# A change to a kernel

A Trainium2 kernel in raw Bass. Each change is traced through the code before it is run; then its result is given, and at the end why.

## The inputs

From the reference program:

~~~python
D_MODEL = 1024
BATCH = 1
SEQ = 256
DEPTH = 2
CHUNK = 64
HEAD_DIM = 64
A_HEADS = 8
A_WIDTH = A_HEADS * HEAD_DIM
A_LEFT_CHUNKS = 8
A_BAND = (A_LEFT_CHUNKS + 1) * CHUNK
REL_CLIP = 256
POOL_WINDOWS = (2, 4, 8, 16)
POOL_GROUPS = 4
POOL_GROUP_DIM = 128
B_WIDTH = POOL_GROUPS * POOL_GROUP_DIM
C_HEADS = 4
C_QK_WIDTH = C_HEADS * 2 * HEAD_DIM
C_V_DIM = 2 * HEAD_DIM
C_WIDTH = C_HEADS * C_V_DIM
Q_BLOCK = 128
ROPE_THETA = 500000.0
ROPE_DIM = HEAD_DIM // 4
N_BRANCH = 3
IN_SIZES = [A_WIDTH] * 3 + [B_WIDTH] + [C_QK_WIDTH] * 2 + [C_WIDTH] + [D_MODEL] * N_BRANCH
D_IN = sum(IN_SIZES)
N_EXPERTS = 64
TOP_K = 8
N_GROUPS = 8
TOPK_GROUPS = 4
EXPERT_DIM = 256
ROUTED_SCALE = 2.5
DISPATCH_BLOCK = 128
DN_ALPHA = (2 * DEPTH) ** 0.25
DN_BETA = (8 * DEPTH) ** -0.25
LN_EPS = 1e-5
RMS_EPS = 1e-5
kernel_name = "hybrid_chunk_causal_moe_trunk"
_drawn_inputs = setup_inputs
def setup_inputs(seed: int = 0) -> dict:
    key = jax.random.key(seed)
    ks = jax.random.split(key, 24)
    L, D, E, F = DEPTH, D_MODEL, N_EXPERTS, EXPERT_DIM
    def nrm(k, shape, scale):
        return jax.random.normal(k, shape, jnp.float32) * scale
    return {
        "x": nrm(ks[0], (BATCH, SEQ, D), 1.0),
        "w_in": nrm(ks[1], (L, D, D_IN), D ** -0.5),
        "rel_bias": nrm(ks[2], (L, A_HEADS, 2 * REL_CLIP + 1), 0.2),
        "pool_w": nrm(ks[3], (L, POOL_GROUPS, POOL_GROUP_DIM, POOL_GROUP_DIM), POOL_GROUP_DIM ** -0.5),
        "pool_scale": 1.0 + nrm(ks[4], (L, B_WIDTH), 0.05),
        "lambda_q1": nrm(ks[5], (L, HEAD_DIM), 0.1),
        "lambda_k1": nrm(ks[6], (L, HEAD_DIM), 0.1),
        "lambda_q2": nrm(ks[7], (L, HEAD_DIM), 0.1),
        "lambda_k2": nrm(ks[8], (L, HEAD_DIM), 0.1),
        "subln_g": 1.0 + nrm(ks[9], (L, C_V_DIM), 0.05),
        "w_branch_a": nrm(ks[10], (L, A_WIDTH, D), A_WIDTH ** -0.5),
        "w_branch_b": nrm(ks[11], (L, B_WIDTH, D), B_WIDTH ** -0.5),
        "w_branch_c": nrm(ks[12], (L, C_WIDTH, D), C_WIDTH ** -0.5),
        "w_out": nrm(ks[13], (L, D, D), D ** -0.5 * DN_BETA),
        "ln1_g": 1.0 + nrm(ks[14], (L, D), 0.05),
        "ln1_b": nrm(ks[15], (L, D), 0.02),
        "router_w": nrm(ks[16], (L, D, E), D ** -0.5),
        "router_bias": nrm(ks[17], (L, E), 0.01),
        "expert_w_gate_up": nrm(ks[18], (L, E, D, 2 * F), D ** -0.5),
        "expert_w_down": nrm(ks[19], (L, E, F, D), F ** -0.5 * DN_BETA),
        "shared_w_gate_up": nrm(ks[20], (L, D, 2 * F), D ** -0.5),
        "shared_w_down": nrm(ks[21], (L, F, D), F ** -0.5 * DN_BETA),
        "ln2_g": 1.0 + nrm(ks[22], (L, D), 0.05),
        "ln2_b": nrm(ks[23], (L, D), 0.02),
    }
def setup_inputs(seed=0):
    import zlib
    import numpy as np
    out = dict(_drawn_inputs(seed))
    spreads = {}
    factors = {}
    for name, (base, spread) in spreads.items():
        noise = np.random.default_rng([zlib.crc32(name.encode()), seed]).standard_normal(out[name].shape)
        drawn = base * np.exp(spread * noise) if base else spread * noise
        out[name] = __import__('jax').numpy.asarray(drawn.astype(out[name].dtype))
    for name, factor in factors.items():
        out[name] = (out[name] * factor).astype(out[name].dtype)
    return out
~~~

## The kernel

This version passes the check below. Parts that the changes do not touch are left out, as marked.

~~~python
from contextlib import ExitStack
import concourse.bass as bass
from concourse import mybir
F32 = mybir.dt.float32
BF16 = mybir.dt.bfloat16
I32 = mybir.dt.int32
ALU = mybir.AluOpType
ACT = mybir.ActivationFunctionType
AX = mybir.AxisListType.X
P = 128
D = 1024
KD = D // P
S = 256
TT = S // P
L = 2
CHUNK = 64
WIDTH = 512
KW = WIDTH // P
NE = 64
PAIRS = NE // 2
FE = 256
KF = FE // P
SLOTS = 64
ROUNDS = S // SLOTS
GROUPS = 8
TOPK_GROUPS = 4
ROUTED_SCALE = 2.5
ALPHA = (2 * L) ** 0.25
LN_EPS = 1e-5
RMS_EPS = 1e-5
REL_CLIP = 256
NEG = -1e30
POOL_WINDOWS = (2, 4, 8, 16)
ROPE_THETA = 500000.0
ROPE_DIM = 16
CONST = {}
CONST_COLS = 0
# ... lines 38 to 41 left out
Z_BLOCKS = [("qa", 0), ("ka", 512), ("va", 1024), ("qc", 2048), ("kc", 2560), ("vc", 3072), ("ub", 1536),
            ("ga", 3584), ("ga", 4096), ("gb", 4608), ("gb", 5120), ("gc", 5632), ("gc", 6144)]
BLOCKS = ([("z", b) for b in range(9)] + [("branch", 0)] + [("z", 9), ("z", 10), ("branch", 1)]
          + [("z", 11), ("z", 12), ("branch", 2), ("out", 0), ("out", 1), ("shared_up", 0), ("shared_down", 0)])
NB = len(BLOCKS)
UNITS = 8
def unit(i):
    return i // 4, (i % 4) // 2, i % 2
def plan():
    sc = lambda i: [("scores", i, 0), ("scores", i, 1)]
    tr = lambda i: [("turn", i, j) for j in range(2 if unit(i)[0] == 0 else 1)]
    after = {
        6: sc(0), 7: tr(0) + sc(1), 8: [("pv", 0, 0)] + tr(1) + sc(2) + [("rope", 0, 0), ("rope", 0, 1)],
        9: [("pv", 1, 0)] + tr(2) + sc(3), 10: [("pv", 2, 0)] + tr(3) + [("rope", 1, 0), ("rope", 1, 1)],
        11: [("pv", 3, 0)], 12: sc(4), 13: tr(4) + sc(5), 14: [("pv", 4, 0)] + tr(5) + sc(6),
        15: [("pv", 5, 0)] + tr(6) + sc(7) + [("pool", 0, 0), ("pool", 1, 0)],
        16: [("pv", 6, 0)] + tr(7), 17: [("pv", 7, 0)] + [("branch", 0, j) for j in range(4)],
        18: [("rms", 0, 0), ("rms", 1, 0)],
        21: [("branch", 1, j) for j in range(4)], 25: [("branch", 2, j) for j in range(4)],
    }
    tasks = [("xt", 0, g) for g in range(4)]
    for u in range(2 * len(Z_BLOCKS)):
        tasks.append(("z", u, 0))
        tasks += after.get(u, [])
    return tasks + [("xt", 1, g) for g in range(4)] + [("router", 0, 0), ("shared", 0, 0), ("shared", 1, 0),
                                                       ("rank", 0, 0)]
PLAN = plan()
NT = len(PLAN)
INDEX = {task: n for n, task in enumerate(PLAN)}
RING = 4
LAST_OF_BLOCK = {}
for _n, (_kind, _b) in enumerate(BLOCKS):
    if _kind == "z":
        LAST_OF_BLOCK[_n] = ("z", 2 * _b + 1, 0)
    elif _kind == "branch":
        LAST_OF_BLOCK[_n] = ("branch", _b, 3)
    elif _kind == "shared_up":
        LAST_OF_BLOCK[_n] = ("shared", 1, 0)
BLOCK_OF_Z = {b: n for n, (kind, b) in enumerate(BLOCKS) if kind == "z"}
BLOCK_OF = {(kind, b): n for n, (kind, b) in enumerate(BLOCKS) if kind != "z"}
def build(nc, x, w_in, rel_bias, pool_w, pool_scale, lambda_q1, lambda_k1, lambda_q2, lambda_k2, subln_g,
# ... lines 83 to 85 left out
    with ExitStack() as ctx:
        def sb(name, shape, dt=F32):
            return ctx.enter_context(nc.sbuf_tensor(name, shape, dt))
        def sem(name):
            return ctx.enter_context(nc.semaphore(name))
        ring_w = sb("ring_w", [P, 2, 4096])
        gu_a = sb("gu_a", [P, 2, KD, 2 * FE])
        dn_a = sb("dn_a", [P, 2, KF, D])
        x_tok = sb("x_tok", [P, TT, D])
        x_t = sb("x_t", [P, KD, S])
        cst = sb("cst", [P, CONST_COLS])
        ln_gb = sb("ln_gb", [P, 2, D])
        pool_w_sb = sb("pool_w_sb", [P, L, KW, P])
        pool_s_sb = sb("pool_s_sb", [P, L, KW])
        subln_sb = sb("subln_sb", [P, L])
# ... lines 101 to 105 left out
        nlam = sb("nlam", [P, L])
        lam_sum = sb("lam_sum", [P, L, 2])
# ... lines 108 to 111 left out
        mean_var = sb("mean_var", [P, TT, 2])
        std = sb("std", [P, TT])
        rstd = sb("rstd", [P, TT])
        score = sb("score", [P, TT, NE])
        choice = sb("choice", [P, TT, NE])
        replaced = sb("replaced", [P, TT, NE])
        sel = sb("sel", [P, TT, NE])
        sel_b = sb("sel_b", [P, TT, NE], BF16)
        top = sb("top", [P, TT * GROUPS, 8])
        group_s = sb("group_s", [P, TT, GROUPS])
        beats = sb("beats", [P, TT, GROUPS, GROUPS])
        ties = sb("ties", [P, TT, GROUPS, GROUPS])
        group_r = sb("group_r", [P, TT, GROUPS])
        wsum = sb("wsum", [P, TT])
        count_f = sb("count_f", [P, 1])
        count_i = sb("count_i", [P, L], I32)
        slot_of = sb("slot_of", [P, TT, ROUNDS * NE + 2])
        gate_of = sb("gate_of", [P, TT, ROUNDS * NE + 2])
        arena = sb("arena", [P, 19840])
        def view(at, *shape, dt=F32):
            size = 1
            for n in shape:
                size *= n
            words = size if dt == F32 else size // 2
            v = arena[:, at:at + words]
            if dt != F32:
                v = v.bitcast(dt)
            if len(shape) == 2:
                v = v.rearrange("p (a b) -> p a b", a=shape[0])
            elif len(shape) == 3:
                v = v.rearrange("p (a b c) -> p a b c", a=shape[0], b=shape[1])
            return v
# ... lines 144 to 151 left out
        hid = view(18176, FE)
        hid_t = view(18432, KF, P)
        onehot = view(18688, TT, P, dt=BF16)
        sh_silu = view(18816, KF, S)
        sh_t = view(19328, KF, S)
        gu, dn = [gu_a[:], gu_b], [dn_a[:], dn_b]
        rest = [xe_t, y_sb.rearrange("p (a b) -> p a b", a=KD)]
        qa_t, ka_t, va = view(0, KW, S), view(1024, KW, S), view(2048, TT, WIDTH)
        qc_t, kc_t, vc = view(3072, KW, S), view(4096, KW, S), view(5120, TT, WIDTH)
# ... lines 161 to 166 left out
        sig = view(0, KD, S)
        merged = view(3072, KD, S)
        squares, rms = view(7168, KW, S), view(8192, KW, S)
        lam_in = view(0, L, 4, CHUNK)
        q_t, k_t, v_tok, y_t = [qa_t, qc_t], [ka_t, kc_t], [va, vc], [ya_t, yc_t]
        branch_in = [ya_t, yb_t, yc_t]
        banks = [ctx.enter_context(nc.psum_tensor(f"bank{n}", [P, 512], F32)) for n in range(8)]
        acc = [[banks[2 * t + h] for h in range(2)] for t in range(TT)]
        bank_gather, bank_h, bank_y, bank_t = banks[4:8]
        def const(name):
            a, b = CONST[name]
            return cst[:, a:b]
        ident = const("ident")
        x_in = sem("x_in")
        small_in = sem("small_in")
        bias_in = sem("bias_in")
        ln_in = sem("ln_in")
        block_in = [sem("block_in0"), sem("block_in1")]
# ... lines 185 to 187 left out
        bank_ready = sem("bank_ready")
        bank_free = [sem(f"bank_free{n}") for n in range(RING)]
        setup_done = sem("setup_done")
        setup_pool = sem("setup_pool")
        lam_ready = sem("lam_ready")
        lam_exp = sem("lam_exp")
        bias_masked = sem("bias_masked")
        max_ready = sem("max_ready")
# ... lines 196 to 226 left out
        acc_done = sem("acc_done")
        dve_step = sem("dve_step")
        loads_cleared = sem("loads_cleared")
        def at(l, task):
            n = l * NT + INDEX[task]
            return n, n % RING, n // RING
        def bank(l, task):
            return banks[4 + at(l, task)[1]]
        def wait_task(eng, l, task):
            eng.wait_ge(bank_ready, at(l, task)[0] + 1)
        def wait_evac(eng, l, task):
            _, b, uses = at(l, task)
            eng.wait_ge(bank_free[b], uses + 1)
        def free(ins, l, task):
            ins.then_inc(bank_free[at(l, task)[1]], 1)
        def rounds_of(eng, l):
            eng.wait_ge(count_ready, l + 1)
            most = eng.value_load(count_i[0:1, l:l + 1], min_val=1, max_val=S)
            return eng.snap((most + (SLOTS - 1)) >> 6).with_bounds(min_val=1, max_val=ROUNDS)
        HALVES = PAIRS // 2
        def norm_std(act, l, which):
            for t in range(TT):
                act.wait_ge(var_ready, TT * (2 * l + which) + t + 1)
                nc.scalar.activation(std[:, t:t + 1], mean_var[:, t, 1:2], ACT.Sqrt,
                                     bias=eps[:, 0:1]).then_inc(std_ready, 1)
        block = ctx.enter_context(nc.Block())
        @block.sync
        def _(sp):
            sp.dma_start(x_tok[:], x.rearrange("a (t p) d -> p (a t) d", p=P)).then_inc(x_in, 16)
            sp.dma_start(cst[:], consts).then_inc(x_in, 16)
            def load_block(l, n):
                kind, b = BLOCKS[n]
                slot, before = n % 2, n - 2
                bl = l if before >= 0 else l - 1
                before %= NB
                if bl >= 0:
                    if before in LAST_OF_BLOCK:
                        wait_task(sp, bl, LAST_OF_BLOCK[before])
                    elif BLOCKS[before][0] == "out":
                        sp.wait_ge(h_ready, TT * bl + TT)
                    else:
                        sp.wait_ge(shared_down, bl + 1)
                if kind == "z":
                    c = Z_BLOCKS[b][1]
                    dst = ring_w[:, slot, :].rearrange("p (k n) -> p k n", k=KD)
                    src = w_in[l, :, c:c + WIDTH].rearrange("(p k) n -> p k n", k=KD)
                elif kind == "branch":
                    dst = ring_w[:, slot, :].rearrange("p (k n) -> p k n", k=KW)
                    src = (w_branch_a, w_branch_b, w_branch_c)[b][l].rearrange("(k p) n -> p k n", p=P)
                elif kind == "out":
                    dst = ring_w[:, slot, :].rearrange("p (k n) -> p k n", k=KD)
                    src = w_out[l, :, 512 * b:512 * b + 512].rearrange("(k p) n -> p k n", p=P)
                elif kind == "shared_up":
                    dst = ring_w[:, slot, :]
                    src = shared_w_gate_up[l].rearrange("(p k) n -> p (k n)", k=KD)
                else:
                    dst = ring_w[:, slot, 0:KF * D].rearrange("p (k n) -> p k n", k=KF)
                    src = shared_w_down[l].rearrange("(k p) n -> p k n", p=P)
                sp.dma_start(dst, src).then_inc(block_in[slot], 16)
            def load_pair(l, slot, pair):
                sp.dma_start(gu[slot], expert_w_gate_up[l, bass.ds(2 * pair, 2)]
                             .rearrange("e (p k) n -> p e k n", k=KD)).then_inc(gu_in[slot], 16)
            def load_down(l, slot, pair):
                sp.dma_start(dn[slot], expert_w_down[l, bass.ds(2 * pair, 2)]
                             .rearrange("e (p k) n -> p e k n", k=KF)).then_inc(dn_in[slot], 16)
            start = 0
            for l in range(L):
                load_block(l, 0)
                load_block(l, 1)
                if l:
                    sp.wait_ge(acc_done, l)
                load_pair(l, 0, 0)
                load_down(l, 0, 0)
                for n in range(2, NB - 2):
                    load_block(l, n)
                sp.wait_ge(h_ready, TT * l + TT)
                for n in range(NB - 2, NB):
                    load_block(l, n)
# ... lines 305 to 307 left out
                with sp.Fori(0, rounds * HALVES - 1) as i:
                    done = 2 * (i + start)
                    pair = 2 * ((i + 1) & (HALVES - 1))
                    for slot in range(2):
                        sp.wait_ge(up_done, done + slot + 1)
                        sp.sem_inc(loads_cleared, 1)
                        load_pair(l, slot, pair + slot)
                        sp.wait_ge(y_done, 2 * (done + slot) + 2)
                        sp.sem_inc(loads_cleared, 1)
                        load_down(l, slot, pair + slot)
                start = start + rounds * HALVES
            for t in range(TT):
                sp.wait_ge(ln_done, TT * (2 * L - 1) + t + 1)
                sp.dma_start(out[0, P * t:P * t + P, :], x_tok[:, t, :]).then_inc(out_done, 16)
            sp.wait_ge(out_done, 16 * TT)
        @block.gpsimd
        def _(pool):
            pool.memset(slot_of[:, :, ROUNDS * NE:], -1.0).then_inc(setup_pool, 1)
            pool.memset(gate_of[:, :, ROUNDS * NE:], 0.0).then_inc(setup_pool, 1)
            for l in range(L):
                pool.wait_ge(bias_in, 16 * (l + 1))
                pool.memset(bias_rev[0:CHUNK, :, 0:CHUNK], NEG).then_inc(bias_masked, 1)
                for i in range(UNITS):
                    g = l * UNITS + i
                    branch, qt, _ = unit(i)
                    W = P * (qt + 1)
                    p = probs[i % 2][:, :, 0:W]
                    pool.wait_ge(recip_ready, g + 1)
                    scale = recips[:, i % 2, :].unsqueeze(2).to_broadcast([P, 4, W])
                    ins = pool.tensor_tensor(p, p, scale, ALU.mult)
                    if branch == 0:
                        ins.then_inc(probs_ready, 1)
                    else:
                        ins.then_inc(scaled, 1)
                        pool.wait_ge(scaled, l * 4 + i - 3)
                        pool.tensor_tensor(p[:, 0::2, :], p[:, 0::2, :], p[:, 1::2, :], ALU.add).then_inc(probs_ready, 1)
                for t in range(TT):
                    for n in range(2):
                        k = 3 * TT * l + 3 * t + n
                        pool.wait_ge(part_ready, k + 1)
                        src = x_tok[:, t, :].rearrange("p (q k) -> p k q", k=KD) if n == 0 else rest[t]
                        if n:
                            pool.wait_ge(rest_ready, 2 * TT * l + 2 * t + n)
                        pool.tensor_tensor(rest[t], src, parts[n][:, t], ALU.subtract).then_inc(rest_ready, 1)
                pool.wait_ge(part_ready, 3 * TT * (l + 1))
                pool.memset(y_sb[:, 0:512], 0.0).then_inc(y_ready, 1)
                pool.memset(y_sb[:, 512:D], 0.0).then_inc(y_ready, 1)
                pool.memset(gates_t, 0.0).then_inc(gates_t_ready, 1)
        @block.scalar
        def _(act):
            def load_ln(l, which):
                g, b = ((ln1_g, ln1_b), (ln2_g, ln2_b))[which]
                act.dma_start(ln_gb[:, 0, :], g[l].partition_broadcast(P)).then_inc(ln_in, 16)
                act.dma_start(ln_gb[:, 1, :], b[l].partition_broadcast(P)).then_inc(ln_in, 16)
            def load_bias(l):
                head = 2 * REL_CLIP + 1
                rows = bass.AP(tensor=rel_bias.tensor, offset=rel_bias.offset + l * 8 * head + REL_CLIP - P + 1,
                               ap=[[1, P], [head, 8], [1, S]])
                act.dma_start(bias_rev, rows).then_inc(bias_in, 16)
            smalls = 0
            for l in range(L):
                for n, vec in enumerate((lambda_q1, lambda_k1, lambda_q2, lambda_k2)):
                    act.dma_start(lam_in[:, l, n, :], vec[l].partition_broadcast(P)).then_inc(small_in, 16)
                act.dma_start(rbias_sb[:, l, :], router_bias[l].partition_broadcast(P)).then_inc(small_in, 16)
                act.dma_start(router_sb[:, l], router_w[l].rearrange("(p k) e -> p k e", k=KD)).then_inc(small_in, 16)
                act.dma_start(pool_w_sb[:, l], pool_w[l].rearrange("g c d -> c g d")).then_inc(small_in, 16)
                with nc.allow_non_contiguous_dma(reason="a few hundred words, once"):
                    act.dma_start(pool_s_sb[:, l], pool_scale[l].rearrange("(g p) -> p g", p=P)).then_inc(small_in, 16)
                    act.dma_start(subln_sb[:, l:l + 1], subln_g[l].rearrange("(p a) -> p a", a=1)).then_inc(small_in, 16)
            load_bias(0)
            load_ln(0, 0)
            act.wait_ge(lam_ready, 1)
            nc.scalar.activation(lam_sum[:], lam_sum[:], ACT.Exp).then_inc(lam_exp, 1)
            start = 0
            for l in range(L):
                for task in PLAN:
                    kind, i, j = task
                    b = bank(l, task)
                    if kind == "xt" and j % 2 == 0:
                        wait_task(act, l, task)
                        free(nc.scalar.copy(x_t[:, 2 * j:2 * j + 2, :], b[:].rearrange("p (c n) -> p c n", c=2)),
                             l, task)
                    elif kind == "z":
                        wait_task(act, l, task)
                        name, half = Z_BLOCKS[i // 2][0], i % 2
                        if name in ("ga", "gb", "gc"):
                            v = (i - 14) % 4
                            if name != "ga":
                                wait_evac(act, l, ("branch", 0 if name == "gb" else 1, v))
                            ins = nc.scalar.activation(sig[:, 2 * v:2 * v + 2, :],
                                                       b[:].rearrange("p (c n) -> p c n", c=2), ACT.Exp, scale=-1.0)
                        elif name in ("va", "vc"):
                            ins = nc.scalar.copy((va if name == "va" else vc)[:, half, :], b[:])
                        else:
                            dst = {"qa": qa_t, "ka": ka_t, "qc": qc_t, "kc": kc_t, "ub": ub_t}[name]
                            ins = nc.scalar.copy(dst[:, 2 * half:2 * half + 2, :],
                                                 b[:].rearrange("p (c n) -> p c n", c=2))
                        free(ins, l, task)
                    elif kind == "scores" and j == 1:
                        g, W = l * UNITS + i, P * (unit(i)[1] + 1)
                        act.wait_ge(max_ready, g + 1)
                        for m in range(4):
# ... lines 410 to 442 left out
                def gather_out(n, half):
                    act.wait_ge(gathered, 2 * (n + l) + half + 1)
                    nc.scalar.copy(xe_t[:, 4 * half:4 * half + 4, :],
                                   bank_gather[:].rearrange("p (c n) -> p c n", c=4)).then_inc(xe_ready, 1)
# ... lines 447 to 465 left out
        def _(dve):
            steps = [0]
            def step(ins):
                ins.then_inc(dve_step, 1)
                steps[0] += 1
            def settle():
                dve.wait_ge(dve_step, steps[0])
            v = nc.vector
            dve.wait_ge(x_in, 32)
            v.tensor_copy(before_b[:], const("before")).then_inc(setup_done, 1)
            v.tensor_copy(ones_b[:], const("ones")).then_inc(setup_done, 1)
            v.memset(eps[:, 0:1], LN_EPS).then_inc(setup_done, 1)
            v.memset(eps[:, 1:2], RMS_EPS).then_inc(setup_done, 1)
            dve.wait_ge(small_in, 16 * 9 * L)
            for l in range(L):
                step(v.tensor_tensor(lam_in[:, l, 0::2, :], lam_in[:, l, 0::2, :], lam_in[:, l, 1::2, :], ALU.mult))
                step(v.tensor_scalar(subln_sb[:, l:l + 1], subln_sb[:, l:l + 1], 1.0 - lambda_init[l], None, ALU.mult))
            settle()
            for l in range(L):
                ins = v.tensor_reduce(lam_sum[:, l, :], lam_in[:, l, 0::2, :], AX, ALU.add)
                if l < L - 1:
                    step(ins)
            ins.then_inc(lam_ready, 1)
            dve.wait_ge(lam_exp, 1)
            step(v.tensor_tensor(nlam[:], lam_sum[:, :, 1], lam_sum[:, :, 0], ALU.subtract))
            settle()
            for l in range(L):
                step(v.tensor_scalar(nlam[:, l:l + 1], nlam[:, l:l + 1], -lambda_init[l], None, ALU.add))
            def norm(l, which):
                k = 2 * l + which
                dve.wait_ge(ln_in, 32 * (k + 1))
                for t in range(TT):
                    if which == 0:
                        dve.wait_ge(h_ready, TT * l + t + 1)
                    else:
                        dve.wait_ge(acc_done, l + 1)
                    row = x_tok[:, t, :]
                    for h in range(2):
                        part = x_tok[:, t, 512 * h:512 * h + 512]
                        step(v.scalar_tensor_tensor(out=part, in0=part, scalar=ALPHA, in1=acc[t][h][:],
                                                    op0=ALU.mult, op1=ALU.add))
                    settle()
                    for h in range(2):
                        step(v.bn_stats(stats[:, h, :], x_tok[:, t, 512 * h:512 * h + 512]))
                    settle()
                    v.bn_aggr(mean_var[:, t, :], stats[:].rearrange("p a b -> p (a b)")).then_inc(var_ready, 1)
                    dve.wait_ge(std_ready, TT * k + t + 1)
                    step(v.reciprocal(rstd[:, t:t + 1], std[:, t:t + 1]))
                    settle()
                    step(v.tensor_scalar(row, row, mean_var[:, t, 0:1], rstd[:, t:t + 1], ALU.subtract, ALU.mult))
                    settle()
                    step(v.tensor_tensor(row, row, ln_gb[:, 0, :], ALU.mult))
                    settle()
                    v.tensor_tensor(row, row, ln_gb[:, 1, :], ALU.add).then_inc(ln_done, 1)
# ... lines 520 to 617 left out
            def slots(n, l, col):
                iota = const("iota").unsqueeze(1).unsqueeze(1).to_broadcast([P, TT, 2, SLOTS])
                rank = slot_of[:, :, bass.ds(col, 2)].unsqueeze(3).to_broadcast([P, TT, 2, SLOTS])
                gate = gate_of[:, :, bass.ds(col, 2)].unsqueeze(3).to_broadcast([P, TT, 2, SLOTS])
                hot = onehot.rearrange("p t (e c) -> p t e c", e=2)
                if not isinstance(n, int) or n + l:
                    dve.wait_ge(sg_ready, n + l)
                v.tensor_tensor(hot, rank, iota, ALU.is_equal).then_inc(s_ready, 1)
                dve.wait_ge(s_ready, n + l + 1)
                v.tensor_tensor(gates.rearrange("p t (e c) -> p t e c", e=2), hot, gate, ALU.mult).then_inc(sg_ready, 1)
            start = 0
            for l in range(L):
                for task in PLAN:
                    kind, i, j = task
                    b = bank(l, task)
                    pair = b[:].rearrange("p (c n) -> p c n", c=2)
                    if kind == "xt" and j % 2 == 1:
                        wait_task(dve, l, task)
                        free(v.tensor_copy(x_t[:, 2 * j:2 * j + 2, :], pair), l, task)
                    elif kind == "scores":
                        branch, qt, g = unit(i)
                        W = P * (qt + 1)
                        wait_task(dve, l, task)
                        if i >= 2:
                            wait_task(dve, l, ("turn", i - 2, 1 if unit(i - 2)[0] == 0 else 0))
                        if branch == 0:
                            if (i, j) == (0, 0):
# ... lines 645 to 675 left out
                    elif kind == "rope":
# ... lines 677 to 686 left out
                        wait_evac(dve, l, task)
                        v.tensor_tensor(raw, plain, turned, ALU.add).then_inc(rope_ready, 1)
                    elif kind == "pool":
                        wait_task(dve, l, task)
# ... lines 691 to 695 left out
                    elif kind == "rms":
# ... lines 697 to 699 left out
                        settle()
                        v.scalar_tensor_tensor(out=y, in0=y, scalar=subln_sb[:, l:l + 1], in1=r, op0=ALU.mult,
                                               op1=ALU.mult).then_inc(yc_ready, 1)
                    elif kind == "z" and i >= 14:
                        s = sig[:, 2 * ((i - 14) % 4):2 * ((i - 14) % 4) + 2, :]
                        wait_evac(dve, l, task)
                        step(v.tensor_scalar(s, s, 1.0, None, ALU.add))
                        settle()
                        step(v.reciprocal(s, s))
                    elif kind == "branch":
                        wait_task(dve, l, task)
                        settle()
                        s, m = sig[:, 2 * j:2 * j + 2, :], merged[:, 2 * j:2 * j + 2, :]
                        if i == 0:
                            free(v.tensor_tensor(m, pair, s, ALU.mult), l, task)
# ... lines 715 to 758 left out
        def _(pe):
            mm = nc.tensor.matmul
            pe.wait_ge(setup_done, 4)
            def acquire(l, task):
                n, b, uses = at(l, task)
                if uses:
                    pe.wait_ge(bank_free[b], uses)
            def block_ready(l, n):
                pe.wait_ge(block_in[n % 2], 16 * (l * (NB // 2) + n // 2 + 1))
            def slot_of_block(n, k):
                return ring_w[:, n % 2, :].rearrange("p (k n) -> p k n", k=k)
            start = 0
            for l in range(L):
                for task in PLAN:
# ... lines 773 to 807 left out
                                ins = nc.tensor.transpose(b[:, S * c + P * t:S * c + P * t + P],
                                                          x_tok[:, t, 2 * j + c::KD], ident)
                    elif kind == "z":
                        n = BLOCK_OF_Z[i // 2]
                        if i == 0:
                            for g in range(4):
                                wait_evac(pe, l, ("xt", 0, g))
                        if i % 2 == 0:
                            block_ready(l, n)
                        w, half = slot_of_block(n, KD), i % 2
                        if Z_BLOCKS[i // 2][0] in ("va", "vc"):
                            for k in range(KD):
                                ins = mm(b[:], x_t[:, k, P * half:P * half + P], w[:, k, :], start=(k == 0),
                                         stop=(k == KD - 1))
                        else:
                            for c in range(2):
                                col = P * (2 * half + c)
                                for k in range(KD):
                                    ins = mm(b[:, S * c:S * c + S], w[:, k, col:col + P], x_t[:, k, :], start=(k == 0),
                                             stop=(k == KD - 1))
                    elif kind == "scores":
                        branch, qt, g = unit(i)
                        W = P * (qt + 1)
# ... lines 831 to 839 left out
                    elif kind == "turn":
                        branch, qt, g = unit(i)
                        pe.wait_ge(probs_ready, l * UNITS + i + 1)
                        maps = (2 * j, 2 * j + 1) if branch == 0 else (0, 2)
                        for n, m in enumerate(maps):
# ... lines 845 to 922 left out
                def gather(n, half):
                    for c in range(4):
                        k = 4 * half + c
                        for t in range(TT):
                            for part in range(3):
                                ins = mm(bank_gather[:, P * c:P * c + P], parts[part][:, t, k, :], onehot[:, t, :],
                                         start=(t == 0 and part == 0), stop=(t == TT - 1 and part == 2))
                    ins.then_inc(gathered, 1)
                def combine(half):
                    for t in range(TT):
                        ins = mm(acc[t][half][:], gates_t[:, P * t:P * t + P], y_sb[:, 512 * half:512 * half + 512],
                                 start=False, stop=True, skip_group_check=True)
                    return ins
# ... lines 936 to 993 left out
    def put(name, value):
        a, b = CONST[name]
        c[:, a:b] = value
    p = np.arange(P)
    half = ROPE_DIM // 2
# ... lines 999 to 1023 left out
_INS = ["x", "w_in", "rel_bias", "pool_w", "pool_scale", "lambda_q1", "lambda_k1", "lambda_q2", "lambda_k2",
        "subln_g", "w_branch_a", "w_branch_b", "w_branch_c", "w_out", "ln1_g", "ln1_b", "router_w", "router_bias",
        "expert_w_gate_up", "expert_w_down", "shared_w_gate_up", "shared_w_down", "ln2_g", "ln2_b"]
def kernel(**inputs):
# ... lines 1028 to 1033 left out
    for name in _INS:
        a = _np.ascontiguousarray(inputs[name])
        arrays[f"in_{name}"] = a
        args.append(nc.dram_tensor(f"in_{name}", a.shape, _mybir.dt.from_np(a.dtype), kind="ExternalInput").ap())
    table = _constants()
    arrays["in_consts"] = table
    args.append(nc.dram_tensor("in_consts", table.shape, _mybir.dt.from_np(table.dtype), kind="ExternalInput").ap())
    args.append([0.8 - 0.6 * float(_np.exp(-0.3 * l)) for l in range(L)])
    args.append(nc.dram_tensor("out_0", (1, S, D), _mybir.dt.float32, kind="ExternalOutput").ap())
# ... lines 1043 to 1046 left out
~~~

## The check

Each version is built for the chip and then run in the instruction-level simulator with its race detector on. The run must end, and the outputs must be finite and agree with the reference within bounds. A version can fail by a data race, a semaphore race, a deadlock, NaN or inf, wrong values, a read of memory that it has not written, or a refusal by the build. The simulator fills memory that was never written with NaN and refuses most reads of bytes that still belong to an earlier tile. The race detector takes semaphore waits and drains, with what follows from them, as order. Queue order serves between TensorE's matmuls and transposes, except in the row-tile case below; on another engine it does not order a compute instruction's write after an earlier compute instruction's read, whatever the distance. It also counts as data races, when nothing orders them, two engines on one PSUM bank and 32-partition quadrant, reads included; two matmuls from different row tiles of one tiling mode into one bank and quadrant; and two Pool instructions in which different Q7 cores both read or both write the same 16 partitions, the cores being counted from each operand's start partition. A wait on an engine's compute instruction covers its earlier compute instructions. Most reads of SBUF or PSUM bytes last written under another tensor's name are refused, padding included.

## Change 1, to the kernel above

~~~diff
--- before.py
+++ after.py
@@ -2,6 +2,7 @@
 import concourse.bass as bass
 from concourse import mybir
 F32 = mybir.dt.float32
+F32R = mybir.dt.float32r
 BF16 = mybir.dt.bfloat16
 I32 = mybir.dt.int32
 ALU = mybir.AluOpType
@@ -44,6 +45,7 @@
 BLOCKS = ([("z", b) for b in range(9)] + [("branch", 0)] + [("z", 9), ("z", 10), ("branch", 1)]
           + [("z", 11), ("z", 12), ("branch", 2), ("out", 0), ("out", 1), ("shared_up", 0), ("shared_down", 0)])
 NB = len(BLOCKS)
+WBUFS = 3
 UNITS = 8
 def unit(i):
     return i // 4, (i % 4) // 2, i % 2
@@ -67,13 +69,12 @@
                                                        ("rank", 0, 0)]
 PLAN = plan()
 NT = len(PLAN)
+ZU = 2 * len(Z_BLOCKS)
 INDEX = {task: n for n, task in enumerate(PLAN)}
 RING = 4
 LAST_OF_BLOCK = {}
 for _n, (_kind, _b) in enumerate(BLOCKS):
-    if _kind == "z":
-        LAST_OF_BLOCK[_n] = ("z", 2 * _b + 1, 0)
-    elif _kind == "branch":
+    if _kind == "branch":
         LAST_OF_BLOCK[_n] = ("branch", _b, 3)
     elif _kind == "shared_up":
         LAST_OF_BLOCK[_n] = ("shared", 1, 0)
@@ -89,10 +90,7 @@
         def sem(name):
             return ctx.enter_context(nc.semaphore(name))
         ring_w = sb("ring_w", [P, 2, 4096])
-        gu_a = sb("gu_a", [P, 2, KD, 2 * FE])
-        dn_a = sb("dn_a", [P, 2, KF, D])
         x_tok = sb("x_tok", [P, TT, D])
-        x_t = sb("x_t", [P, KD, S])
         cst = sb("cst", [P, CONST_COLS])
         ln_gb = sb("ln_gb", [P, 2, D])
         pool_w_sb = sb("pool_w_sb", [P, L, KW, P])
@@ -112,22 +110,38 @@
         mean_var = sb("mean_var", [P, TT, 2])
         std = sb("std", [P, TT])
         rstd = sb("rstd", [P, TT])
-        score = sb("score", [P, TT, NE])
-        choice = sb("choice", [P, TT, NE])
-        replaced = sb("replaced", [P, TT, NE])
-        sel = sb("sel", [P, TT, NE])
         sel_b = sb("sel_b", [P, TT, NE], BF16)
-        top = sb("top", [P, TT * GROUPS, 8])
         group_s = sb("group_s", [P, TT, GROUPS])
-        beats = sb("beats", [P, TT, GROUPS, GROUPS])
-        ties = sb("ties", [P, TT, GROUPS, GROUPS])
         group_r = sb("group_r", [P, TT, GROUPS])
         wsum = sb("wsum", [P, TT])
         count_f = sb("count_f", [P, 1])
         count_i = sb("count_i", [P, L], I32)
         slot_of = sb("slot_of", [P, TT, ROUNDS * NE + 2])
         gate_of = sb("gate_of", [P, TT, ROUNDS * NE + 2])
-        arena = sb("arena", [P, 19840])
+        def region(name, size):
+            first = (nc.sbuf_base + 31) // 32 * 32
+            sb(name, [P, size // 4])
+            return lambda n, offset, shape, dt=F32: nc.alloc_sbuf_tensor_at(n, shape, dt, offset=first + offset)
+        KB = 1024
+        place = region("weights_region", 48 * KB)
+        gu_a = place("gu_a", 0, [P, 2, KD, 2 * FE])
+        dn_a = place("dn_a", 32 * KB, [P, 2, KF, D])
+        w_hi = [place(f"w_hi{n}", 16 * n * KB, [P, KD, S], F32R) for n in range(WBUFS)]
+        w_lo = [place(f"w_lo{n}", (16 * n + 8) * KB, [P, KD, S], F32R) for n in range(WBUFS)]
+        place = region("x_region", 16 * KB)
+        x_hi = place("x_hi", 0, [P, KD, S], F32R)
+        x_lo = place("x_lo", 8 * KB, [P, KD, S], F32R)
+        x_t = place("x_t", 0, [P, KD, S])
+        score = place("score", 8 * KB, [P, TT, NE])
+        choice = place("choice", 8 * KB + 512, [P, TT, NE])
+        replaced = place("replaced", 9 * KB, [P, TT, NE])
+        sel = place("sel", 9 * KB + 512, [P, TT, NE])
+        top = place("top", 10 * KB, [P, TT * GROUPS, 8])
+        beats = place("beats", 10 * KB + 512, [P, TT, GROUPS, GROUPS])
+        ties = place("ties", 11 * KB, [P, TT, GROUPS, GROUPS])
+        sh_silu = place("sh_silu", 12 * KB, [P, KF, S])[:]
+        sh_t = place("sh_t", 14 * KB, [P, KF, S])[:]
+        arena = sb("arena", [P, 18816])
         def view(at, *shape, dt=F32):
             size = 1
             for n in shape:
@@ -152,8 +166,6 @@
         hid = view(18176, FE)
         hid_t = view(18432, KF, P)
         onehot = view(18688, TT, P, dt=BF16)
-        sh_silu = view(18816, KF, S)
-        sh_t = view(19328, KF, S)
         gu, dn = [gu_a[:], gu_b], [dn_a[:], dn_b]
         rest = [xe_t, y_sb.rearrange("p (a b) -> p a b", a=KD)]
         qa_t, ka_t, va = view(0, KW, S), view(1024, KW, S), view(2048, TT, WIDTH)
@@ -167,7 +179,7 @@
         sig = view(0, KD, S)
         merged = view(3072, KD, S)
         squares, rms = view(7168, KW, S), view(8192, KW, S)
-        lam_in = view(0, L, 4, CHUNK)
+        lam_in = view(12288, L, 4, CHUNK)
         q_t, k_t, v_tok, y_t = [qa_t, qc_t], [ka_t, kc_t], [va, vc], [ya_t, yc_t]
         branch_in = [ya_t, yb_t, yc_t]
         banks = [ctx.enter_context(nc.psum_tensor(f"bank{n}", [P, 512], F32)) for n in range(8)]
@@ -189,6 +201,9 @@
         bank_free = [sem(f"bank_free{n}") for n in range(RING)]
         setup_done = sem("setup_done")
         setup_pool = sem("setup_pool")
+        x_hi_ready = sem("x_hi_ready")
+        w_hi_ready = sem("w_hi_ready")
+        w_lo_ready = sem("w_lo_ready")
         lam_ready = sem("lam_ready")
         lam_exp = sem("lam_exp")
         bias_masked = sem("bias_masked")
@@ -243,6 +258,9 @@
             eng.wait_ge(count_ready, l + 1)
             most = eng.value_load(count_i[0:1, l:l + 1], min_val=1, max_val=S)
             return eng.snap((most + (SLOTS - 1)) >> 6).with_bounds(min_val=1, max_val=ROUNDS)
+        def z_chunk(u):
+            return ring_w[:, BLOCK_OF_Z[u // 2] % 2, :].rearrange("p (k n) -> p k n", k=KD)[
+                :, :, S * (u % 2):S * (u % 2) + S]
         HALVES = PAIRS // 2
         def norm_std(act, l, which):
             for t in range(TT):
@@ -260,7 +278,9 @@
                 bl = l if before >= 0 else l - 1
                 before %= NB
                 if bl >= 0:
-                    if before in LAST_OF_BLOCK:
+                    if BLOCKS[before][0] == "z":
+                        sp.wait_ge(w_lo_ready, ZU * bl + 2 * BLOCKS[before][1] + 2)
+                    elif before in LAST_OF_BLOCK:
                         wait_task(sp, bl, LAST_OF_BLOCK[before])
                     elif BLOCKS[before][0] == "out":
                         sp.wait_ge(h_ready, TT * bl + TT)
@@ -293,12 +313,11 @@
             for l in range(L):
                 load_block(l, 0)
                 load_block(l, 1)
-                if l:
-                    sp.wait_ge(acc_done, l)
+                for n in range(2, NB - 2):
+                    load_block(l, n)
+                wait_task(sp, l, ("z", ZU - 1, 0))
                 load_pair(l, 0, 0)
                 load_down(l, 0, 0)
-                for n in range(2, NB - 2):
-                    load_block(l, n)
                 sp.wait_ge(h_ready, TT * l + TT)
                 for n in range(NB - 2, NB):
                     load_block(l, n)
@@ -324,10 +343,21 @@
         def _(pool):
             pool.memset(slot_of[:, :, ROUNDS * NE:], -1.0).then_inc(setup_pool, 1)
             pool.memset(gate_of[:, :, ROUNDS * NE:], 0.0).then_inc(setup_pool, 1)
+            def split_low(l, u):
+                pool.wait_ge(w_hi_ready, ZU * l + u + 1)
+                pool.tensor_tensor(w_lo[u % WBUFS][:], z_chunk(u), w_hi[u % WBUFS][:].bitcast(F32),
+                                   ALU.subtract).then_inc(w_lo_ready, 1)
             for l in range(L):
+                for u in range(WBUFS):
+                    split_low(l, u)
                 pool.wait_ge(bias_in, 16 * (l + 1))
                 pool.memset(bias_rev[0:CHUNK, :, 0:CHUNK], NEG).then_inc(bias_masked, 1)
-                for i in range(UNITS):
+                for task in PLAN:
+                    kind, i, j = task
+                    if kind == "z" and i + WBUFS < ZU:
+                        split_low(l, i + WBUFS)
+                    if kind != "scores" or j == 0:
+                        continue
                     g = l * UNITS + i
                     branch, qt, _ = unit(i)
                     W = P * (qt + 1)
@@ -376,33 +406,46 @@
                     act.dma_start(subln_sb[:, l:l + 1], subln_g[l].rearrange("(p a) -> p a", a=1)).then_inc(small_in, 16)
             load_bias(0)
             load_ln(0, 0)
-            act.wait_ge(lam_ready, 1)
-            nc.scalar.activation(lam_sum[:], lam_sum[:], ACT.Exp).then_inc(lam_exp, 1)
+            def split_high(l, u):
+                n = BLOCK_OF_Z[u // 2]
+                if u % 2 == 0:
+                    act.wait_ge(block_in[n % 2], 16 * (l * (NB // 2) + n // 2 + 1))
+                nc.scalar.copy(w_hi[u % WBUFS][:], z_chunk(u)).then_inc(w_hi_ready, 1)
             start = 0
             for l in range(L):
+                for u in range(WBUFS):
+                    split_high(l, u)
                 for task in PLAN:
                     kind, i, j = task
                     b = bank(l, task)
-                    if kind == "xt" and j % 2 == 0:
+                    if l == 0 and task == ("z", 4, 0):
+                        act.wait_ge(lam_ready, 1)
+                        nc.scalar.activation(lam_sum[:], lam_sum[:], ACT.Exp).then_inc(lam_exp, 1)
+                    if kind == "xt" and i == 0:
+                        wait_task(act, l, task)
+                        nc.scalar.copy(x_hi[:, 2 * j:2 * j + 2, :],
+                                       b[:].rearrange("p (c n) -> p c n", c=2)).then_inc(x_hi_ready, 1)
+                    elif kind == "xt" and j % 2 == 0:
                         wait_task(act, l, task)
                         free(nc.scalar.copy(x_t[:, 2 * j:2 * j + 2, :], b[:].rearrange("p (c n) -> p c n", c=2)),
                              l, task)
                     elif kind == "z":
                         wait_task(act, l, task)
                         name, half = Z_BLOCKS[i // 2][0], i % 2
+                        two = b[:].rearrange("p (c n) -> p c n", c=2)
                         if name in ("ga", "gb", "gc"):
                             v = (i - 14) % 4
                             if name != "ga":
                                 wait_evac(act, l, ("branch", 0 if name == "gb" else 1, v))
-                            ins = nc.scalar.activation(sig[:, 2 * v:2 * v + 2, :],
-                                                       b[:].rearrange("p (c n) -> p c n", c=2), ACT.Exp, scale=-1.0)
+                            ins = nc.scalar.activation(sig[:, 2 * v:2 * v + 2, :], two, ACT.Sigmoid)
                         elif name in ("va", "vc"):
-                            ins = nc.scalar.copy((va if name == "va" else vc)[:, half, :], b[:])
+                            ins = nc.scalar.copy((va if name == "va" else vc)[:, :, S * half:S * half + S], two)
                         else:
                             dst = {"qa": qa_t, "ka": ka_t, "qc": qc_t, "kc": kc_t, "ub": ub_t}[name]
-                            ins = nc.scalar.copy(dst[:, 2 * half:2 * half + 2, :],
-                                                 b[:].rearrange("p (c n) -> p c n", c=2))
+                            ins = nc.scalar.copy(dst[:, 2 * half:2 * half + 2, :], two)
                         free(ins, l, task)
+                        if i + WBUFS < ZU:
+                            split_high(l, i + WBUFS)
                     elif kind == "scores" and j == 1:
                         g, W = l * UNITS + i, P * (unit(i)[1] + 1)
                         act.wait_ge(max_ready, g + 1)
@@ -476,21 +519,22 @@
             v.tensor_copy(ones_b[:], const("ones")).then_inc(setup_done, 1)
             v.memset(eps[:, 0:1], LN_EPS).then_inc(setup_done, 1)
             v.memset(eps[:, 1:2], RMS_EPS).then_inc(setup_done, 1)
-            dve.wait_ge(small_in, 16 * 9 * L)
-            for l in range(L):
-                step(v.tensor_tensor(lam_in[:, l, 0::2, :], lam_in[:, l, 0::2, :], lam_in[:, l, 1::2, :], ALU.mult))
-                step(v.tensor_scalar(subln_sb[:, l:l + 1], subln_sb[:, l:l + 1], 1.0 - lambda_init[l], None, ALU.mult))
-            settle()
-            for l in range(L):
-                ins = v.tensor_reduce(lam_sum[:, l, :], lam_in[:, l, 0::2, :], AX, ALU.add)
-                if l < L - 1:
-                    step(ins)
-            ins.then_inc(lam_ready, 1)
-            dve.wait_ge(lam_exp, 1)
-            step(v.tensor_tensor(nlam[:], lam_sum[:, :, 1], lam_sum[:, :, 0], ALU.subtract))
-            settle()
-            for l in range(L):
-                step(v.tensor_scalar(nlam[:, l:l + 1], nlam[:, l:l + 1], -lambda_init[l], None, ALU.add))
+            def lambdas():
+                dve.wait_ge(small_in, 16 * 9 * L)
+                for l in range(L):
+                    step(v.tensor_tensor(lam_in[:, l, 0::2, :], lam_in[:, l, 0::2, :], lam_in[:, l, 1::2, :], ALU.mult))
+                    step(v.tensor_scalar(subln_sb[:, l:l + 1], subln_sb[:, l:l + 1], 1.0 - lambda_init[l], None, ALU.mult))
+                settle()
+                for l in range(L):
+                    ins = v.tensor_reduce(lam_sum[:, l, :], lam_in[:, l, 0::2, :], AX, ALU.add)
+                    if l < L - 1:
+                        step(ins)
+                ins.then_inc(lam_ready, 1)
+                dve.wait_ge(lam_exp, 1)
+                step(v.tensor_tensor(nlam[:], lam_sum[:, :, 1], lam_sum[:, :, 0], ALU.subtract))
+                settle()
+                for l in range(L):
+                    step(v.tensor_scalar(nlam[:, l:l + 1], nlam[:, l:l + 1], -lambda_init[l], None, ALU.add))
             def norm(l, which):
                 k = 2 * l + which
                 dve.wait_ge(ln_in, 32 * (k + 1))
@@ -631,7 +675,13 @@
                     kind, i, j = task
                     b = bank(l, task)
                     pair = b[:].rearrange("p (c n) -> p c n", c=2)
-                    if kind == "xt" and j % 2 == 1:
+                    if kind == "xt" and i == 0:
+                        dve.wait_ge(x_hi_ready, 4 * l + j + 1)
+                        free(v.tensor_tensor(x_lo[:, 2 * j:2 * j + 2, :], pair,
+                                             x_hi[:, 2 * j:2 * j + 2, :].bitcast(F32), ALU.subtract), l, task)
+                        if (l, j) == (0, 3):
+                            lambdas()
+                    elif kind == "xt" and j % 2 == 1:
                         wait_task(dve, l, task)
                         free(v.tensor_copy(x_t[:, 2 * j:2 * j + 2, :], pair), l, task)
                     elif kind == "scores":
@@ -700,15 +750,11 @@
                         settle()
                         v.scalar_tensor_tensor(out=y, in0=y, scalar=subln_sb[:, l:l + 1], in1=r, op0=ALU.mult,
                                                op1=ALU.mult).then_inc(yc_ready, 1)
-                    elif kind == "z" and i >= 14:
-                        s = sig[:, 2 * ((i - 14) % 4):2 * ((i - 14) % 4) + 2, :]
-                        wait_evac(dve, l, task)
-                        step(v.tensor_scalar(s, s, 1.0, None, ALU.add))
-                        settle()
-                        step(v.reciprocal(s, s))
                     elif kind == "branch":
                         wait_task(dve, l, task)
-                        settle()
+                        wait_evac(dve, l, ("z", 14 + 4 * i + j, 0))
+                        if i:
+                            settle()
                         s, m = sig[:, 2 * j:2 * j + 2, :], merged[:, 2 * j:2 * j + 2, :]
                         if i == 0:
                             free(v.tensor_tensor(m, pair, s, ALU.mult), l, task)
@@ -808,23 +854,23 @@
                                 ins = nc.tensor.transpose(b[:, S * c + P * t:S * c + P * t + P],
                                                           x_tok[:, t, 2 * j + c::KD], ident)
                     elif kind == "z":
-                        n = BLOCK_OF_Z[i // 2]
                         if i == 0:
                             for g in range(4):
                                 wait_evac(pe, l, ("xt", 0, g))
-                        if i % 2 == 0:
-                            block_ready(l, n)
-                        w, half = slot_of_block(n, KD), i % 2
-                        if Z_BLOCKS[i // 2][0] in ("va", "vc"):
+                        pe.wait_ge(w_lo_ready, ZU * l + i + 1)
+                        hi, lo = w_hi[i % WBUFS], w_lo[i % WBUFS]
+                        by_token = Z_BLOCKS[i // 2][0] in ("va", "vc")
+                        for c in range(2):
+                            cols = slice(P * c, P * c + P)
                             for k in range(KD):
-                                ins = mm(b[:], x_t[:, k, P * half:P * half + P], w[:, k, :], start=(k == 0),
-                                         stop=(k == KD - 1))
-                        else:
-                            for c in range(2):
-                                col = P * (2 * half + c)
-                                for k in range(KD):
-                                    ins = mm(b[:, S * c:S * c + S], w[:, k, col:col + P], x_t[:, k, :], start=(k == 0),
-                                             stop=(k == KD - 1))
+                                for a, w in ((0, 0), (0, 1), (1, 0)):
+                                    wk, xk = (hi, lo)[a][:, k, :], (x_hi, x_lo)[w][:, k, :]
+                                    if by_token:
+                                        lhs, rhs = (x_hi, x_lo)[a][:, k, cols], (hi, lo)[w][:, k, :]
+                                    else:
+                                        lhs, rhs = wk[:, cols], xk
+                                    ins = mm(b[:, S * c:S * c + S], lhs, rhs, start=(k == 0 and a + w == 0),
+                                             stop=(k == KD - 1 and a == 1))
                     elif kind == "scores":
                         branch, qt, g = unit(i)
                         W = P * (qt + 1)
~~~

### Trace

1. Diff, hunk by hunk.
- `F32R`, `WBUFS = 3`, `ZU = 26`: new constants. `LAST_OF_BLOCK` loses its z entries.
- `gu_a`, `dn_a`, `x_t`, the router scratch, `sh_silu` and `sh_t` move into two regions. `w_hi`/`w_lo` alias `gu_a`/`dn_a`, and `x_hi`/`x_lo` alias `x_t` and the scratch. The arena shrinks and `lam_in` moves to word 12288.
- New semaphores `x_hi_ready`, `w_hi_ready`, `w_lo_ready`; new helper `z_chunk`.
- SP: a z block's slot is released by `w_lo_ready`. The first expert load waits on z 25 instead of `acc_done`.
- Pool: `split_low`, and its unit loop follows PLAN.
- ACT: `split_high`, `x_hi`, Sigmoid, a new va/vc layout, lambda exp before z 4.
- DVE: `lambdas()` after xt 3, `x_lo`, gate steps removed, a conditional settle in branch.
- PE: z becomes three float32r products per k, on `w_hi`, `w_lo`, `x_hi`, `x_lo`.

2. Sizes. `gu_a` is 2·8·512·4 = 32 KiB and `dn_a` is 2·2·1024·4 = 16 KiB, together 48. Three hi/lo pairs of 8 KiB each also make 48. In `x_region`, seven 512-byte scratch tensors run from 8 KiB to 11.5 KiB, `sh_silu` takes 12–14 KiB and `sh_t` 14–16. Removed: 32+16+8+3.5+4 = 63.5 KiB. Added: 64. Net growth is about 0.5 KiB; the total cannot be formed. The arena ends at 18816, and `onehot` takes 18688 plus 256 bf16 (128 words), which ends exactly there.

3. Does a w buffer get overwritten early? ACT writes `w_hi[0]` for u=3 after `wait_task` on z 0, so PE has read it. PE had waited `w_lo_ready >= 1`, so Pool has read it too. Pool writes `w_lo[0]` for u=3 after `w_hi_ready >= 4`, which follows z 0. At i=12 the same chain serves u=15. The last is i=22, u=25, and i=23 stops. The counts close.

4. Ring slot release. Block n=2 (z 2) over n=0 waits `w_lo_ready >= 2`. Pool's chunk reads are then complete, and ACT's preceded them through `w_hi_ready`. Branch blocks still release through `wait_task`. In layer 1, n=0 follows index 18, shared_up, as before. `block_in[n%2]` reaches 16·(10l+n//2+1), and no later DMA on a slot is issued before the earlier one has been consumed.

5. Layer boundary. Could `split_high(1, 0)` overwrite `gu_a` while PE still reads it? ACT's `norm_std` for the second norm waits `var_ready`, and DVE raises that after `acc_done >= l+1`. Its call site is left out, but `std_ready` must reach layer 0's count for that norm to finish. The other way, `load_pair(1,0,0)` waits on z 25 of the layer, after all 26 units' matmuls. Each reader uses the name that last wrote the bytes.

6. `x_region`. ACT writes `x_hi`, DVE waits `x_hi_ready >= 4l+j+1`, reads the same PSUM bank and `x_hi`, writes `x_lo`, then frees the bank. ACT and DVE are ordered on the bank. PE's z 0 waits all four evacuations. `x_t` is rewritten after xt(1, j) reaches `bank_ready`, behind z 25. In layer 1 the `x_lo` write over DVE's own scratch follows transposes of the normalised tokens, which depend on `ln_done`; the PE wait on it lies in left-out lines.

7. Products. For c=0, k=0 the terms are (0,0), (0,1), (1,0), and only the first has `start`. At k=7 the term with a=1 stops. c=1 then starts in the same bank; its clear touches bits only, and c=0 is finished. Non-token: `lhs` is 128 weight columns, N=256. The missing lo·lo term is second order.

8. va layout. For by_token, c is the token tile and the chunk supplies columns 256·half, so the bank holds tile c at S·c. The copy into `va[:, :, S*half:S*half+S]` from `two` matches. pv 0 comes after z 8. The bank ring has by then forced z 4 and z 5 to be evacuated, so needing both halves does no harm.

9. Lambdas. DVE stops in `lambdas()` for `lam_exp`, which ACT gives before z 4. ACT needs z 0..3 first, and those need ACT and Pool only; z units up to 3 use banks freed by xt. Pool's first three `split_low` calls need no DVE. No cycle. Word 12288 now holds `lam_in` until z 4. Which views share it is left out, `bias_rev` (loaded early) among the candidates.

10. Gates. Removing the add and reciprocal with Sigmoid gives 1/(1+e^-x) directly. Branch (i, j) waits on z 14+4i+j: branch 0 on 14..17, branch 1 on 18..21, branch 2 on 22..25. ACT rewrites `sig` only after `wait_evac` on the previous branch. With i=0 there is no settle: `m` overlays `qc_t`/`kc_t`, last touched on DVE by rope. `rope_ready` through the PE scores should order it. The `m` written at i=0 reaches i=1 by `bank_free`, ACT, then z 18+j.

11. Can ACT's look-ahead close a cycle? After z 17 it calls `split_high(20)`, block z 10, n=11. Its slot was block 9's, branch 0, so SP waits for ("branch", 0, 3). PE reaches that after pv 7 and four branch tasks. Order: z 16, pv 6, turn 7, z 17, pv 7, br 0..3. br 3 reuses pv 7's bank and needs it free. If ACT evacuated pv 7, it would be waiting for a block that cannot load. The pv evacuator is in left-out lines, so this stays open. The next such place is z 24 after z 21. br(1,3) needs z 21's bank, which `free(ins, l, task)` released before `split_high`. That one closes.

12. Does Pool's order stall? Unit i is handled at ("scores", i, 1), before its turn. At unit 0, Pool has already done `split_low(9)`, so PE may pass z 7 to z 9. recip 0 needs scores only. Unit 7 follows z 15, ahead of `split_low(20)`. No stall shows.

13. Legality. Pool touches SBUF only (`ring_w`, `w_hi`, `w_lo`). DVE has one PSUM input. All elements are 4 bytes. The Trainium skill does not say how float32r rounds on write, but the remainder is taken from the stored hi through `bitcast(F32)`, so rounding is compensated.

14. Weighing. The printed chains all close. The riskiest new access is the `w_hi` overwrite, closed by `wait_task(act, l, task)` before `split_high`. The main residual danger is a deadlock at `split_high(20)`, dependent on who frees pv 7; next is the new place of `lam_in`. No fault follows from printed lines, so a pass is forecast, with that reserve.

Verdict before the run: it passes the check (chance of passing: 62 in 100).

### Result

The version passed the check.

## Why change 1 passed

A near version failed with a data race:

~~~text
RaceCondition: Single-core race (core 0)
WRITE(arena) without proper synchronization with prior op READ(arena) which is DVE instruction #13, but this WRITE is only synchronized with DVE instructions through #8.
Prior Instruction I-1129 : DVE TensorReduce wait:S[dve_step]>=4 out=[dt.float32@lam_sum_set:[[4, 128], [1, 2]]] in=[dt.float32@arena_set:[[18816, 128], [128, 2], [1, 64]]] op=AluOpType.add axis=AxisListType.X  update:S[dve_step]++1
Current Instruction I-568 : ACT TensorCopy wait:S[bank_ready]>=5 out=[dt.float32@arena_set:[[18816, 128], [1, 512]]] in=[dt.float32@bank4_set:[[512, 128], [1, 512]]]  update:S[bank_free0]++1
~~~

From that version to this one:

~~~diff
--- before.py
+++ after.py
@@ -180,5 +180,5 @@
         merged = view(3072, KD, S)
         squares, rms = view(7168, KW, S), view(8192, KW, S)
-        lam_in = view(0, L, 4, CHUNK)
+        lam_in = view(12288, L, 4, CHUNK)
         q_t, k_t, v_tok, y_t = [qa_t, qc_t], [ka_t, kc_t], [va, vc], [ya_t, yc_t]
         branch_in = [ya_t, yb_t, yc_t]
~~~

The change moves the lambda work from before the first `xt` task to after the DVE's fourth `x_lo` subtraction, and moves ACT's `lam_ready` wait to just before z 4. ACT therefore runs z 0 to z 3 with no order against `lambdas()`. In the near version `lam_in = view(0, L, 4, CHUNK)` covers arena words 0 to 511, exactly the words that z 0's copy into `qa_t[:, 0:2, :]` writes.

The message names that pair: I-1129, the first TensorReduce over `lam_in`, and I-568, ACT's copy on `bank_ready >= 5` (z 0 is task 4). ACT is ordered only through DVE instruction 8: four setup instructions and four `x_lo` subtractions, which z 0 waits for through `bank_free`. The reduce is instruction 13, after the two multiplies and two `subln_sb` scalings.

`view(12288, L, 4, CHUNK)` takes words 12288 to 12799. The early copies z 0 to z 3 fill only `qa_t` and `ka_t`, words 0 to 2047. Before z 4, ACT waits for `lam_ready`, which comes after both reduces, so later ACT writes are ordered. In the passing kernel before the change, ACT waited for `lam_ready` before every PLAN task. The rule is the checker's: accesses on two engines to the same words, at least one of them a write, need a wait between them.

On a chip. No chip run of this version is shown, and a pass in the simulator leaves that open.

The trace in hindsight. The forecast was right. Step 9 comes nearest: it places `lambdas()` against z 0 to z 3 and finds no cycle. It never says that the old word 0 would collide with `qa_t`, and it leaves the owner of word 12288 open, so the decisive protection is noted only in part. The pass shows no flagged conflict at word 12288. It also removes step 11's doubt about a deadlock at `split_high(20)`. Step 5 (call site of `norm_std`), step 6 (PE's wait on `ln_done`), step 11 (who evacuates pv 7) and step 9's mention of `bias_rev` rest on left-out lines or a guess.

To carry over. When a setup computation is moved later so that it overlaps the main loop, list every buffer it still reads, and check that no other engine's early writes fall on those words before the wait that marks its end.
